# A change to a kernel

A Trainium2 kernel in Tile. Each change is traced through the code before it is run; then its result is given, and at the end why.

## The reference

~~~python
import jax, jax.numpy as jnp
from jax import lax
import numpy as np
D_MODEL = 1024
BATCH = 1
SEQ = 128
DEPTH = 1
DEC_BATCH = 1
DEC_SEQ = 512
PAST_LEN = 128
GRID_W = 64
N_HEADS = 16
N_KV_HEADS = 4
HEAD_DIM = 64
ATT_WIDTH = N_HEADS * HEAD_DIM
KV_WIDTH = N_KV_HEADS * HEAD_DIM
CONV_WIDTH = D_MODEL
CONV_K = 3
D_FF = 2816
Q_BLOCK = 128
ROPE_THETA = 10000.0
AXIS_DIM = HEAD_DIM // 2
N_ADA = 6
EPS = 1e-6
IN_SPLITS = (ATT_WIDTH, KV_WIDTH, KV_WIDTH, CONV_WIDTH, CONV_WIDTH, CONV_WIDTH, D_MODEL, D_MODEL)
IN_WIDTH = 3 * CONV_WIDTH + ATT_WIDTH + 2 * KV_WIDTH + 2 * D_MODEL
kernel_name = "hybrid_diffusion_prefix_gqa_shortconv_step"
def rms_norm(x, g):
    xf = x.astype(jnp.float32)
    y = xf * lax.rsqrt(jnp.mean(xf * xf, axis=-1, keepdims=True) + EPS)
    return (y * g.astype(jnp.float32)).astype(x.dtype)
def dwconv3(x, w):
    xp = jnp.pad(x, ((0, 0), (1, 1), (0, 0)))
    return w[0] * xp[:, :-2] + w[1] * xp[:, 1:-1] + w[2] * xp[:, 2:]
def axial_rope_tables(n):
    rows = n // GRID_W
    row = jnp.repeat(jnp.arange(rows, dtype=jnp.float32), GRID_W)
    col = jnp.tile(jnp.arange(GRID_W, dtype=jnp.float32), rows)
    inv = jnp.power(ROPE_THETA, -jnp.arange(0, AXIS_DIM, 2, dtype=jnp.float32) / AXIS_DIM)
    ang_r = row[:, None] * inv[None, :]
    ang_c = col[:, None] * inv[None, :]
    return (jnp.cos(ang_r), jnp.sin(ang_r), jnp.cos(ang_c), jnp.sin(ang_c))
def _rotate(xh, cos, sin):
    half = xh.shape[-1] // 2
    x1, x2 = xh[..., :half], xh[..., half:]
    c = cos[None, :, None, :]
    s = sin[None, :, None, :]
    return jnp.concatenate([x1 * c - x2 * s, x1 * s + x2 * c], axis=-1)
def apply_axial_rope(x, tabs):
    cr, sr, cc, sc = tabs
    xf = x.astype(jnp.float32)
    out = jnp.concatenate([_rotate(xf[..., :AXIS_DIM], cr, sr), _rotate(xf[..., AXIS_DIM:], cc, sc)], axis=-1)
    return out.astype(x.dtype)
def block_attention(q, k, v):
    B, N, H, D = q.shape
    KV = k.shape[2]
    G = H // KV
    qb_len = Q_BLOCK if N % Q_BLOCK == 0 else N
    nb = N // qb_len
    scale = D ** -0.5
    qb = q.reshape(B, nb, qb_len, KV, G, D).transpose(1, 0, 2, 3, 4, 5)
    def one_block(qblk):
        s = jnp.einsum('bqkgd,btkd->bkgqt', qblk, k).astype(jnp.float32) * scale
        p = jax.nn.softmax(s, axis=-1).astype(v.dtype)
        return jnp.einsum('bkgqt,btkd->bqkgd', p, v)
    o = lax.map(one_block, qb)
    return o.transpose(1, 0, 2, 3, 4, 5).reshape(B, N, H * D)
def mixer(u, p, rope_tabs, ctx_k, ctx_v):
    B, N, _ = u.shape
    z = u @ p["w_in"]
    idx = np.cumsum(np.array(IN_SPLITS))[:-1].tolist()
    q, k, v, b_gate, c_gate, x_in, g_att, g_conv = jnp.split(z, idx, axis=-1)
    q = rms_norm(q.reshape(B, N, N_HEADS, HEAD_DIM), p["q_norm"])
    k = rms_norm(k.reshape(B, N, N_KV_HEADS, HEAD_DIM), p["k_norm"])
    v = v.reshape(B, N, N_KV_HEADS, HEAD_DIM)
    if rope_tabs is None:
        q_used, keys, vals = q, k, v
    else:
        q_used = apply_axial_rope(q, rope_tabs)
        keys = jnp.concatenate([ctx_k.astype(k.dtype), apply_axial_rope(k, rope_tabs)], axis=1)
        vals = jnp.concatenate([ctx_v.astype(v.dtype), v], axis=1)
    att = block_attention(q_used, keys, vals) @ p["w_att_out"]
    conv = (b_gate * dwconv3(c_gate * x_in, p["conv_w"])) @ p["w_conv_out"]
    merged = jax.nn.sigmoid(g_att) * att + jax.nn.sigmoid(g_conv) * conv
    return merged @ p["w_o"], k, v
def conv_ffn(u, p):
    up = dwconv3(u @ p["w_up"], p["conv_ffn"])
    g, val = jnp.split(up, 2, axis=-1)
    return (jax.nn.silu(g) * val) @ p["w_down"]
def trunk_layer(h, ada, p, rope_tabs, ctx_k, ctx_v):
    sh1, sc1, g1, sh2, sc2, g2 = jnp.split(ada, N_ADA, axis=-1)
    u = rms_norm(h, p["g_pre1"]) * (1 + sc1) + sh1
    mo, k, v = mixer(u, p, rope_tabs, ctx_k, ctx_v)
    h = h + g1 * rms_norm(mo, p["g_post1"])
    u = rms_norm(h, p["g_pre2"]) * (1 + sc2) + sh2
    h = h + g2 * rms_norm(conv_ffn(u, p), p["g_post2"])
    return h, k, v
def setup_inputs(seed: int = 0) -> dict:
    key = jax.random.key(seed)
    ks = jax.random.split(key, 24)
    f32 = jnp.float32
    nrm = lambda k, shape, s: (jax.random.normal(k, shape, f32) * s)
    gain = lambda k, shape: 1.0 + 0.05 * jax.random.normal(k, shape, f32)
    return {
        "x_prompt": nrm(ks[0], (BATCH, SEQ, D_MODEL), 1.0),
        "x_sample": nrm(ks[1], (DEC_BATCH, DEC_SEQ, D_MODEL), 1.0),
        "cache_k": nrm(ks[2], (DEC_BATCH, DEPTH, PAST_LEN, N_KV_HEADS, HEAD_DIM), 1.0),
        "cache_v": nrm(ks[3], (DEC_BATCH, DEPTH, PAST_LEN, N_KV_HEADS, HEAD_DIM), 1.0),
        "c": nrm(ks[4], (DEC_BATCH, D_MODEL), 1.0),
        "c_ctx": nrm(ks[5], (D_MODEL,), 1.0),
        "w_ada": nrm(ks[6], (DEPTH, D_MODEL, N_ADA * D_MODEL), 0.5 * D_MODEL ** -0.5),
        "b_ada": nrm(ks[7], (DEPTH, N_ADA * D_MODEL), 0.01),
        "g_pre1": gain(ks[8], (DEPTH, D_MODEL)),
        "g_post1": gain(ks[9], (DEPTH, D_MODEL)),
        "g_pre2": gain(ks[10], (DEPTH, D_MODEL)),
        "g_post2": gain(ks[11], (DEPTH, D_MODEL)),
        "w_in": nrm(ks[12], (DEPTH, D_MODEL, IN_WIDTH), D_MODEL ** -0.5),
        "q_norm": gain(ks[13], (DEPTH, HEAD_DIM)),
        "k_norm": gain(ks[14], (DEPTH, HEAD_DIM)),
        "w_att_out": nrm(ks[15], (DEPTH, ATT_WIDTH, D_MODEL), ATT_WIDTH ** -0.5),
        "conv_w": nrm(ks[16], (DEPTH, CONV_K, CONV_WIDTH), CONV_K ** -0.5),
        "w_conv_out": nrm(ks[17], (DEPTH, CONV_WIDTH, D_MODEL), CONV_WIDTH ** -0.5),
        "w_o": nrm(ks[18], (DEPTH, D_MODEL, D_MODEL), D_MODEL ** -0.5),
        "w_up": nrm(ks[19], (DEPTH, D_MODEL, 2 * D_FF), D_MODEL ** -0.5),
        "conv_ffn": nrm(ks[20], (DEPTH, CONV_K, 2 * D_FF), CONV_K ** -0.5),
        "w_down": nrm(ks[21], (DEPTH, D_FF, D_MODEL), D_FF ** -0.5),
    }
def reference(x_prompt, x_sample, cache_k, cache_v, c, c_ctx, w_ada, b_ada, g_pre1, g_post1, g_pre2, g_post2,
              w_in, q_norm, k_norm, w_att_out, conv_w, w_conv_out, w_o, w_up, conv_ffn, w_down):
    rope_tabs = axial_rope_tables(x_sample.shape[1])
    h_p = x_prompt
    h_s = x_sample
    new_ks = []
    new_vs = []
    for i in range(DEPTH):
        p = {
            "g_pre1": g_pre1[i], "g_post1": g_post1[i], "g_pre2": g_pre2[i], "g_post2": g_post2[i],
            "w_in": w_in[i], "q_norm": q_norm[i], "k_norm": k_norm[i], "w_att_out": w_att_out[i],
            "conv_w": conv_w[i], "w_conv_out": w_conv_out[i], "w_o": w_o[i],
            "w_up": w_up[i], "conv_ffn": conv_ffn[i], "w_down": w_down[i],
        }
        ada_ctx = (jax.nn.silu(c_ctx) @ w_ada[i] + b_ada[i])[None, None, :]
        ada_lat = (jax.nn.silu(c) @ w_ada[i] + b_ada[i])[:, None, :]
        h_p, k_ctx, v_ctx = trunk_layer(h_p, ada_ctx, p, None, None, None)
        new_ks.append(k_ctx)
        new_vs.append(v_ctx)
        h_s, _, _ = trunk_layer(h_s, ada_lat, p, rope_tabs, cache_k[:, i], cache_v[:, i])
    new_k = jnp.stack(new_ks, axis=1)
    new_v = jnp.stack(new_vs, axis=1)
    return (h_p, h_s, new_k, new_v)
_drawn_inputs = setup_inputs
def setup_inputs(seed=0):
    import zlib
    import numpy as np
    out = dict(_drawn_inputs(seed))
    spreads = {}
    factors = {'cache_k': 8.0,
     'cache_v': 8.0,
     'b_ada': 3.529,
     'g_post1': 3.463,
     'g_pre2': 2.903,
     'g_post2': 3.943,
     'q_norm': 8.0}
    for name, (base, spread) in spreads.items():
        noise = np.random.default_rng([zlib.crc32(name.encode()), seed]).standard_normal(out[name].shape)
        drawn = base * np.exp(spread * noise) if base else spread * noise
        out[name] = __import__('jax').numpy.asarray(drawn.astype(out[name].dtype))
    for name, factor in factors.items():
        out[name] = (out[name] * factor).astype(out[name].dtype)
    return out
~~~

## The kernel

This version passes the check below. Parts that the changes do not touch are left out, as marked.

~~~python
import math
from contextlib import ExitStack
import numpy as np
import concourse.bass as bass
import concourse.tile as tile
from concourse import mybir
from concourse.masks import make_identity
from concourse._compat import with_exitstack
F32 = mybir.dt.float32
F32R = mybir.dt.float32r
AF = mybir.ActivationFunctionType
ALU = mybir.AluOpType
AX = mybir.AxisListType
D = 1024
KT = 8
NCTX = 128
NTOK = 640
NT = 5
HD = 64
NH = 16
NKV = 4
DFF = 2816
NJ = DFF // 128
NCOL = 644
HALF = NCOL // 2
# ... lines 26 to 33 left out
ZB = 4
# ... lines 35 to 53 left out
def trunk_layer(ctx, tc, x_prompt, x_sample, cache_k, cache_v, c, c_ctx, w_ada, b_ada, g_pre1, g_post1, g_pre2,
# ... lines 55 to 57 left out
    V, S, G, PE = nc.vector, nc.scalar, nc.gpsimd, nc.tensor
    w_ada, b_ada, w_in, w_o, w_up, w_down = w_ada[0], b_ada[0], w_in[0], w_o[0], w_up[0], w_down[0]
# ... lines 60 to 67 left out
    const = ctx.enter_context(tc.tile_pool(name="const", bufs=1))
    wp = ctx.enter_context(tc.tile_pool(name="wp", bufs=3))
    ra = ctx.enter_context(tc.tile_pool(name="ra", bufs=1))
    dp = ctx.enter_context(tc.tile_pool(name="dp", bufs=1, space=bass.MemoryType.DRAM))
# ... lines 72 to 76 left out
    def nm(s):
        cnt[0] += 1
        return f"{s}_{cnt[0]}"
    def region(pool, tag, shape, dtype, name):
        return pool.tile([128] + shape, dtype, tag=tag, name=name)
# ... lines 82 to 90 left out
    def raw_tile():
        return wp.tile([128, 1024], F32, tag="raw", name=nm("raw"), bufs=3)
    class Unit:
        def __init__(self, parts, n):
            self.parts, self.n = parts, n
        def at(self, k, c0=0, cols=None):
            a = k * self.n + c0
            return tuple(x[:, a:a + (self.n if cols is None else cols)] for x in self.parts)
    def split(raw, eng):
        n = raw.shape[1]
        hi = wp.tile([128, 1024], F32R, tag="whi", name=nm("whi"), bufs=3)
        lo = wp.tile([128, 1024], F32R, tag="wlo", name=nm("wlo"), bufs=3)
        S.activation(hi[:, :n], raw, AF.Copy)
        eng.tensor_tensor(out=lo[:, :n], in0=raw, in1=hi[:, :n].bitcast(F32), op=ALU.subtract)
        return hi, lo
    def fetch(i):
        while len(state["raw"]) < min(i, len(units), state["limit"]):
            w, k0, nk, c0, n = units[len(state["raw"])]
            raw = raw_tile()
            nc.sync.dma_start(raw[:, :nk * n].rearrange("p (k c) -> p k c", c=n),
                              w[k0 * 128:(k0 + nk) * 128, c0:c0 + n].rearrange("(k p) c -> p k c", p=128))
            state["raw"].append(raw)
    def cut_upto(m, eng=V):
        while len(state["cut"]) < min(m, len(units), state["limit"]):
            w, k0, nk, c0, n = units[len(state["cut"])]
            raw = state["raw"][len(state["cut"])]
            state["cut"].append(Unit(split(raw[:, :nk * n], eng), n))
    def next_unit(eng=V):
        i = state["next"]
        state["next"] += 1
        fetch(i + 3)
        cut_upto(i + 2, eng)
        return state["cut"][i]
    def mm3(out, ah, al, bh, bl, start, stop):
        PE.matmul(out, ah, bh, start=start, stop=False)
        PE.matmul(out, ah, bl, start=False, stop=False)
        PE.matmul(out, al, bh, start=False, stop=stop)
# ... lines 128 to 132 left out
    def gemm(xh, xl):
        unit, out = next_unit(), ps2()
# ... lines 135 to 137 left out
    ident = const.tile([128, 128], F32, name="ident")
    make_identity(nc, ident)
    sel = const.tile([128, 32], F32, name="sel")
    V.reduce_sum(sel, ident.rearrange("p (j c) -> p c j", c=32), axis=AX.X)
    mhalf = const.tile([128, 8], F32, name="mhalf")
    G.memset(mhalf, -0.5)
    s32 = const.tile([128, 32 * KT + 30], F32, name="s32")
    G.memset(s32, 0.0)
    svec = s32[:, 0:32 * KT].rearrange("p (k c) -> p k c", c=32)
    feat = const.tile([128, 120], F32, name="feat")
    F_B, F_PRE1, F_POST1, F_PRE2, F_POST2, F_CONV = 16, 64, 72, 80, 88, 96
# ... lines 149 to 154 stand in the diff
    UL = region(ra, "r1", [KT, NTOK], F32R, "UL")
    def rstd_of(ssq, n, inv, pool):
        var = pool.tile([128, n], F32, tag=f"var{n}", name=nm("var"), bufs=NT)
        r = pool.tile([128, n], F32, tag=f"rstd{n}", name=nm("rstd"), bufs=NT)
        G.tensor_scalar(out=var, in0=ssq, scalar1=inv, scalar2=EPS, op0=ALU.mult, op1=ALU.add)
        G.tensor_tensor(out=r, in0=var, in1=mhalf[:, :n], op=ALU.pow)
        return r
    def ada_load(raw, c0):
        nc.sync.dma_start(raw.rearrange("p (k c) -> p k c", c=128), w_ada[:, c0:c0 + 128].rearrange("(k p) c -> p k c", p=128))
    def ada_mm(out, raw, row=0, start=True, stop=True):
        for k in range(KT):
            j = 32 * (k % 4)
            PE.matmul(out[j:j + 32, :], s32[:, 32 * k + 30 - row:32 * k + 62 - row], raw[:, k * 128:(k + 1) * 128], start=start and k < 4,
                      stop=stop and k >= 4, tile_position=(0, j))
# ... lines 169 to 198 stand in the diff
        mrow = pool.tile([64, 128], F32, tag="mrow", name=nm("mrow"), bufs=1)
        V.tensor_copy(mrow[0:m, :], pt[0:m, 0:128])
        nc.sync.dma_start(bct[i0 * 2 * KT:i0 * 2 * KT + m, :], mrow[0:m, :])
# ... lines 202 to 205 left out
    kvp_ = atts.enter_context(tc.tile_pool(name="kv", bufs=1))
    fixed = ctx.enter_context(ExitStack())
    fixed.enter_context(tc.manual_schedule(engines={mybir.EngineType.PE, mybir.EngineType.Activation, mybir.EngineType.DVE}))
    with tc.tile_pool(name="pro", bufs=2) as pro, tc.manual_schedule(engines={mybir.EngineType.SP}):
# ... lines 210 to 212 left out
        for _ in range(WARM):
# ... lines 214 to 253 left out
        xns, rs, xps, pas, es = {}, {}, {}, {}, {}
# ... lines 255 to 417 left out
    AH = region(ra, "r2", [KT, NTOK], F32R, "AH")
    AL = region(ra, "r3", [KT, NTOK], F32R, "AL")
    with tc.tile_pool(name="att", bufs=2) as at:
        def wide(shape, s="pr"):
            return at.tile(shape, F32, tag="pr", name=nm(s), bufs=4)
        def rotate(pz, t, i, out, tm, eng=G):
# ... lines 424 to 434 left out
        def squares(pz):
            sq = at.tile([128, 4, HD], F32, tag="z", name=nm("sq"), bufs=ZB)
            S.activation(sq, pz.rearrange("p (h d) -> p h d", d=HD), AF.Square)
            return sq
        def factors(sq, rstd):
            ssq = at.tile([128, 4], F32, tag="ssq", name=nm("ssq"), bufs=NT)
            V.reduce_sum(ssq, sq, axis=AX.X)
            G.tensor_scalar(out=ssq, in0=ssq, scalar1=1.0 / HD, scalar2=EPS, op0=ALU.mult, op1=ALU.add)
            G.tensor_tensor(out=rstd, in0=ssq, in1=mhalf[:, :4], op=ALU.pow)
        QH, QL, rq, qfs = {}, {}, {}, {}
        def q_begin(g):
            rq[g] = at.tile([128, NT, 4], F32, tag="rq", name=nm("rq"), bufs=2)
            QH[g], QL[g] = (at.tile([128, 2, NTOK], F32R, tag=x, name=nm(x), bufs=2) for x in ("QH", "QL"))
# ... lines 448 to 450 left out
                mm3(pz, UH[:, k, sl], UL[:, k, sl], *state["cut"][KT + 2 * g + k // 4].at(k % 4), k == 0, k == KT - 1)
        def q_rotate(pz, g, t, eng=G):
# ... lines 453 to 458 stand in the diff
                PE.transpose(p[:, i * 128:(i + 1) * 128], qfs[g, t][:, 2 * i:2 * i + 2].rearrange("p h d -> p (h d)"), ident)
            src = p[:, 0:256].rearrange("p (i c) -> p i c", i=2)
            qh, ql = (x[g][:, :, t * 128:(t + 1) * 128] for x in (QH, QL))
            S.activation(qh, src, AF.Copy)
            def low():
                V.tensor_tensor(out=ql, in0=src, in1=qh.bitcast(F32), op=ALU.subtract)
            return low
        def q_turn_both(g):
# ... lines 467 to 471 left out
            src = p.rearrange("p (t i c) -> p i t c", t=2, c=128)[:, 0:2]
            qh, ql = (x[g][:, :, 0:256].rearrange("p i (t c) -> p i t c", t=2) for x in (QH, QL))
            def parts():
                S.activation(qh, src, AF.Copy)
                V.tensor_tensor(out=ql, in0=src, in1=qh.bitcast(F32), op=ALU.subtract)
            return parts
        def scores(outs, g, pi, qs, kh, kl, ks):
            for n, (kk, q) in enumerate(((kh, QH[g]), (kl, QH[g]), (kh, QL[g]))):
                for h in range(2):
                    rows = slice(64 * h, 64 * h + 64)
                    PE.matmul(outs[h], q[rows, pi, qs], kk[rows, g, ks], start=n == 0, stop=n == 2, tile_position=(64 * h, 0))
# ... lines 483 to 494 stand in the diff
                kind, i = ring[at_ring[0]]
                if kind == "a":
# ... lines 497 to 500 left out
                at_ring[0] += 1
        def ring_used(n):
            at_ring[1] += n
            ring_load(at_ring[1] + 3)
# ... lines 505 to 551 left out
        PT = {}
        def small(tag, n=1, bufs=4):
            return at.tile([128, n], F32, tag=tag, name=nm(tag), bufs=bufs)
        def cut_hi(i):
            raw = state["raw"][i]
            hi, lo = (wp.tile([128, 1024], F32R, tag=x, name=nm(x), bufs=3) for x in ("whi", "wlo"))
# ... lines 558 to 564 left out
        class Step:
            def __init__(self, g, place=None):
# ... lines 567 to 574 left out
                else:
                    qh, pi, qi = place
                    q0 = NCTX + qh * 256 + qi * 128
                    both = [ps2(), ps2()]
                    for b0, b1 in BLKS:
                        scores([x[:, OFF + b0:OFF + b1] for x in both], g, pi, slice(q0, q0 + 128), KH, KL, slice(b0, b1))
                    self.sc = [x[:, OFF:OFF + NTOK] for x in both]
            def most(self, h):
# ... lines 583 to 602 stand in the diff
                pr, sm = wide([128, NTOK]), small("sm")
                S.activation(pr, self.sc[h], AF.Exp, bias=mx, scale=rs, accum_out=sm)
                self.pr[h] = (pr, sm)
            def shares(self, h):
                if self.ctx:
                    V.reciprocal(self.sm, self.sm)
                    G.tensor_tensor(out=self.pr, in0=self.pr, in1=self.sm.unsqueeze(2).broadcast_to((128, 4, 128)), op=ALU.mult)
                    return
                pr, sm = self.pr[h]
                V.reciprocal(sm, sm)
                G.tensor_tensor(out=pr, in0=pr, in1=sm.broadcast_to((128, NTOK)), op=ALU.mult)
                self.pr[h] = pr
            def turned(self, h):
                p = ps2()
                if self.ctx:
                    for i in range(4):
                        PE.transpose(p[:, i * 128:(i + 1) * 128], self.pr[:, i, :], ident)
                    dst = PT[self.g, "c"] = at.tile([128, 4, 128], F32, tag="PT", name=nm("PT"), bufs=3)
                    return lambda: S.activation(dst, p[:, 0:512].rearrange("p (h c) -> p h c", c=128), AF.Copy)
                qh, pi, qi = self.place
                for k in range(5):
                    PE.transpose(p[:, k * 128:(k + 1) * 128], self.pr[h][:, k * 128:(k + 1) * 128], ident)
                if qi == 0:
                    PT[self.g, qh, pi, h] = at.tile([128, 5, 256], F32, tag="PT", name=nm("PT"), bufs=3)
                dst = PT[self.g, qh, pi, h][:, :, qi * 128:(qi + 1) * 128]
                src = p[:, 0:640].rearrange("p (k c) -> p k c", c=128)
                return lambda v=False: V.tensor_copy(dst, src) if v else S.activation(dst, src, AF.Copy)
        def values(g, pair=None):
            vcol = slice(g * HD, (g + 1) * HD)
            pv = ps1()
            if pair is None:
                pt = PT.pop((g, "c"))
                for h in range(4):
                    o = 64 * (h % 2)
                    PE.matmul(pv[o:o + 64, (h // 2) * 128:(h // 2) * 128 + 128], VV[:, 5, vcol], pt[:, h, :], start=True, stop=True,
                              tile_position=(0, o))
# ... lines 639 to 702 left out
        last.exps(0)
        last.shares(0)
        def third(pz=pz):
# ... lines 706 to 712 stand in the diff
        CUTS = {(0, 1): 10, (0, 2): 11, (0, 8): 12, (1, 2): 13, (1, 8): 14, (2, 2): 15, (2, 8): 16, (3, 6): 17}
        for g in range(NKV):
            if g and g + 1 < NKV:
                q_begin(g + 1)
            for i in range(0 if g else 1, 9):
# ... lines 718 to 725 left out
                if i == 2:
                    hi, lo = values(g)
# ... lines 728 to 739 left out
                qt = None
                if g + 1 < NKV and i in (3, 5, 7):
                    qt = (g + 1, (i - 3) // 2)
                elif i == 0 or i == (2 if g else 1):
                    qt = (g, 3 if i == 0 else 4)
                blk = (i - 3) // 2 if g + 1 == NKV and i in (3, 5, 7) else None
                if i in (4, 6, 8) or (i == 1 and g):
                    hi, lo = values(*((g - 1, 3) if i == 1 else (g, (i - 4) // 2)))
# ... lines 748 to 768 left out
                if second:
                    qt = (0, 4)
# ... lines 771 to 779 left out
                if (g, i) in CUTS:
# ... lines 781 to 783 left out
                    elif i == 2:
                        low2 += halves
                        low2.append(lambda low=low: low(0, 512))
                        halves = [lambda low=low: low(512, 1024)]
                    else:
                        end.append(low)
# ... lines 790 to 792 left out
                    f()
                for f in after2:
                    f()
# ... lines 796 to 802 stand in the diff
                    f()
                if qt and not start:
# ... lines 805 to 811 stand in the diff
                        rotation()
# ... lines 813 to 819 stand in the diff
            b0, b1 = BLKS[blk]
            for k in ks:
                mm3(gate1[:, OFF + b0:OFF + b1], *state["cut"][17].at(k), UH[:, k, b0:b1], UL[:, k, b0:b1], k == 0, k == KT - 1)
        fetch(20)
        gate1_part(0, range(4))
        ada2_fold(acc)
# ... lines 826 to 831 left out
        hi, lo = values(NKV - 1, 3)
        hi()
        lo()
        gate1_part(1, range(4, KT))
    atts.close()
    rb = ctx.enter_context(tc.tile_pool(name="rb", bufs=1))
    MA = region(rb, "r4", [KT, NTOK], F32, "MA")
# ... lines 839 to 844 stand in the diff
    def bank(i):
        if i >= 2 and len(pools) == 1:
            early.close()
            pools.append(ctx.enter_context(tc.tile_pool(name="pb", bufs=1, space=bass.MemoryType.PSUM)))
        return pools[i >= 2].tile([128, 512], F32, tag=f"b{i}", name=nm(f"b{i}"))
    cut, raws, pair, TT = {}, {}, {}, {}
    def hi_of(key, raw, to=None):
        n = raw.shape[1]
        if to is None:
            to = tuple(wp.tile([128, 1024], F32R, tag=x, name=nm(x), bufs=3)[:, :n] for x in ("whi", "wlo"))
        cut[key] = (raw, *to)
        S.activation(to[0], raw, AF.Copy)
    def lo_of(key):
        raw, hi, lo = cut[key]
        V.tensor_tensor(out=lo, in0=raw, in1=hi.bitcast(F32), op=ALU.subtract)
    def block(out, key, half, right, start, stop):
        _, hi, lo = cut[key]
# ... lines 862 to 868 left out
    def temp(tag):
        return sm_.tile([128, HALF], F32, tag=tag, name=nm(tag), bufs=1)
# ... lines 871 to 874 left out
        V.tensor_tensor(out=dst, in0=pair[j][b], in1=pair.pop((j, tag)), op=ALU.add)
    def minus(out, a, b):
        V.tensor_tensor(out=out, in0=a, in1=b, op=ALU.subtract)
    def minus_both(out, a, b):
        V.scalar_tensor_tensor(out=out, in0=a, scalar=-1.0, in1=b, op0=ALU.mult, op1=ALU.subtract)
    RIGHT = {"A11": "B11", "A12": "B21", "S2": "T2", "S1": "T1", "S3": "T3", "S4": "B22", "A22": "T4"}
    PLACE = {"A11": (0, 0), "A12": (0, 1), "S1": (1, 0), "S2": (1, 1), "S3": (2, 0), "S4": (2, 1), "A22": (3, 0)}
    HT = NTOK // 2
    WA = rb.tile([128, 4 * NTOK], F32, tag="r7a", name="WA")
    WB = rb.tile([128, 3328], F32, tag="r7b", name="WB")
    MS = WB[:, 2 * NTOK:2 * NTOK + 2048]
    ROWS = [WA[:, i * NTOK:(i + 1) * NTOK] for i in range(4)] + [WB[:, i * NTOK:(i + 1) * NTOK] for i in range(4)]
# ... lines 887 to 898 stand in the diff
    def right_of(name, x):
        hi, lo = TT["m" + name]
        S.activation(hi, x, AF.Copy)
        V.tensor_tensor(out=lo, in0=x, in1=hi.bitcast(F32), op=ALU.subtract)
    making = [
        lambda: whole(Xa, "B11"), lambda: whole(Xb, "B12"), lambda: minus(Xa, Xa, Xb), lambda: whole(Xc, "B22"),
        lambda: right_of("T1", Xa), lambda: minus(Xb, Xc, Xb), lambda: minus_both(Xc, Xa, Xc), lambda: right_of("T3", Xb),
        lambda: whole(Xd, "B21"), lambda: right_of("T2", Xc), lambda: minus_both(Xd, Xc, Xd), lambda: right_of("T4", Xd)]
    def plain_gemm(n, hi, lo, xh, xl):
# ... lines 908 to 923 left out
        raw = raws[key] = raw_tile()
# ... lines 925 to 934 left out
        def add(out, a, b):
            V.tensor_tensor(out=out, in0=a, in1=b, op=ALU.add)
# ... lines 937 to 941 left out
        src = {0: raws["m", m, 0], 1: MS[:, 0:1024], 2: MS[:, 1024:2048], 3: raws["m", m, 1][:, 512:1024]}[part]
# ... lines 943 to 999 left out
    def mix_last(m):
        S.activation(mrows(m)[1][:, 0:HT], pair["m", m][0], AF.Copy)
    def times(out, a, b, sign=1.0):
        if sign == 1.0:
# ... lines 1004 to 1018 stand in the diff
            lo_of(("m", 0, 0))
            adds[1]()
# ... lines 1021 to 1023 left out
        outs = plain_gemm(j, *unit.parts, AH, AL)
        for out, (b0, b1) in zip(outs, BLKS):
            if j < 2:
                times(MA[:, j, b0:b1], out, MA[:, KT - 2 + j, b0:b1])
# ... lines 1028 to 1034 stand in the diff
        return [feat[:, F_CONV + d * KT + i:F_CONV + d * KT + i + 1] for d in range(3)]
    def conv_tap(y, p, i, d):
        w = taps_of(i)[d]
        for a, b in SEGS:
            o, r = ((a + 1, b), (a, b - 1))[:: 1 if d == 0 else -1]
            V.scalar_tensor_tensor(out=y[:, o[0]:o[1]], in0=p[:, r[0]:r[1]], scalar=w, in1=y[:, o[0]:o[1]], op0=ALU.mult, op1=ALU.add)
    def sigma(x, sign=1.0):
        S.activation(x, x, AF.Sigmoid, scale=sign)
    def b_hi(i, x):
        S.activation(BH[:, i, :], x, AF.Copy)
    def b_lo(i, x):
        minus(BL[:, i, :], x, BH[:, i, :].bitcast(F32))
    for m, (x, i) in enumerate(PAIRS):
# ... lines 1048 to 1050 left out
        before = PAIRS[m - 1] if m else (None, None)
        e, o = 2 * before[1] if m else 0, 2 * before[1] + 1 if m else 0
        if before[0] in ("GA", "GC"):
            r0, r1 = mrows(m - 1)
# ... lines 1055 to 1059 left out
        elif before[0] == "X":
            c0, c1, y0, y1 = ROWS[:4]
# ... lines 1062 to 1068 left out
        elif before[0] == "B":
            c0, c1, y0, y1, b0, b1 = ROWS[:6]
# ... lines 1071 to 1078 left out
    MH = [region(rb, f"r5{x}", [4, NTOK], F32R, f"MH{x}") for x in "ab"]
    ML = [region(rb, f"r6{x}", [4, NTOK], F32R, f"ML{x}") for x in "ab"]
    units += [(w_o, 2 * q, 2, 0, 512) for q in range(4)]
# ... lines 1082 to 1087 stand in the diff
        else:
            cut_upto(state["next"] + 1)
        if j + 3 < KT:
# ... lines 1091 to 1096 stand in the diff
        for out, (b0, b1) in zip(outs, BLKS):
            times(sg[:, b0:b1], out, sg[:, b0:b1])
        V.tensor_tensor(out=sg, in0=sg, in1=MA[:, j, :], op=ALU.add)
        mh, ml = MH[j // 4][:, j % 4, :], ML[j // 4][:, j % 4, :]
        S.activation(mh, sg, AF.Copy)
        minus(ml, sg, mh.bitcast(F32))
    WR = region(ra, "r3", [5, D], F32, "WR")
    TX = region(rb, "r4", [5, D], F32, "TX")
    r7 = [rb.tile([128, n], F32, tag=f"r7{x}", name=f"UF{x}") for n, x in ((4 * NCOL, "a"), (3328, "b"))]
    UFS = [x[:, 0:4 * NCOL].rearrange("p (k c) -> p k c", c=NCOL) for x in r7]
    rows3 = r7[1][:, 4 * NCOL:4 * NCOL + 256].rearrange("p (i c) -> p i c", i=2)
# ... lines 1108 to 1118 stand in the diff
        TT[name] = (z[:, 0], z[:, 1])
    def lent(name):
        return tuple(x.rearrange("p k c -> p (k c)")[:, :1024] for x in TT[name])
    def right_hi(name, src, a=0, b=HALF):
        S.activation(TT[name][0][:, :, a:b], QUAD[src][:, :, a:b], AF.Copy)
    def right_lo(name, src, a=0, b=HALF):
        V.tensor_tensor(out=TT[name][1][:, :, a:b], in0=QUAD[src][:, :, a:b], in1=TT[name][0][:, :, a:b].bitcast(F32), op=ALU.subtract)
    def bload(dst, which, row):
        r0 = (which * 2 + row) * KT
        nc.sync.dma_start(dst.rearrange("p (f c) -> p f c", c=128),
# ... lines 1129 to 1141 left out
        V.tensor_scalar(out=neg, in0=neg, scalar1=-1.0, scalar2=None, op0=ALU.mult)
# ... lines 1143 to 1146 left out
        G.tensor_scalar(out=ssq[t][:, 0:1], in0=ssq[t][:, 0:1], scalar1=D * EPS, scalar2=None, op0=ALU.add)
    def scaled(t, i):
        cs = slice(i * 512, (i + 1) * 512)
        V.tensor_tensor(out=TX[:, 2 + t % 2, cs], in0=(PA, PB)[i][t], in1=WR[:, 1 if t == 0 else 0, cs], op=ALU.mult)
# ... lines 1151 to 1156 left out
        G.tensor_tensor(out=r, in0=r, in1=mhalf[:, 0:1], op=ALU.pow)
# ... lines 1158 to 1162 left out
        V.scalar_tensor_tensor(out=h, in0=TX[:, 2 + t % 2, :], scalar=roots[t], in1=h, op0=ALU.mult, op1=ALU.add)
# ... lines 1164 to 1168 left out
        V.tensor_scalar(out=TX[:, t % 2, :], in0=WR[:, 2 + t % 3, :], scalar1=roots[t], scalar2=None, op0=ALU.mult)
# ... lines 1170 to 1178 left out
        c0 = 1 if t == 0 else 2 + t * 128
# ... lines 1180 to 1215 left out
        dst = crows(j)[i][:, tok * HALF:(tok + 1) * HALF]
        S.activation(dst, plain_out[j, tok, i], AF.Copy, scale=(1.0, -1.0)[i])
# ... lines 1218 to 1254 left out
        V.tensor_tensor(out=ys[0], in0=ys[0], in1=ys[1], op=ALU.mult)
# ... lines 1256 to 1260 left out
    def act_lo(j, eng=V):
        ys, parts = acts(j)
        eng.tensor_tensor(out=parts[1], in0=ys[0], in1=parts[0].bitcast(F32), op=ALU.subtract)
# ... lines 1264 to 1266 left out
            raw = dn["raw"][q] = raw_tile()
# ... lines 1268 to 1273 left out
    def down_lo(q, eng=V):
        hi, lo = (room["wd"][:, i, :] for i in range(2))
        eng.tensor_tensor(out=lo, in0=dn["raw"][q], in1=hi.bitcast(F32), op=ALU.subtract)
    def wd_step(pm, t, act, w, start, stop):
        c0 = 0 if t == 0 else 1 + t * 128
# ... lines 1279 to 1371 left out
        raw = raws["o", q] = raw_tile()
# ... lines 1373 to 1378 left out
    for q in range(4):
        us.append(next_unit())
        if q == 0:
# ... lines 1382 to 1385 left out
            half_cut(3, lent("T3"))
        elif q == 1:
            half_load(0)
            half_cut(0)
        elif q == 2:
            half_load(1)
            plain_load(0, 0)
            plain_load(0, 1)
            ffn_taps(bank(7))
# ... lines 1395 to 1404 stand in the diff
            for k in (2 * q, 2 * q + 1):
                sl = slice(t * 128, (t + 1) * 128)
                mm3(PA[t], MH[k // 4][:, k % 4, sl], ML[k // 4][:, k % 4, sl], *us[q].at(k % 2), k == 0, k == KT - 1)
    KORDER = (0, 1, 2, 3, 6, 7, 4, 5)
    def wo_step(t, i):
        k = KORDER[i]
        sl = slice(t * 128, (t + 1) * 128)
        if i == 0:
            PB[t] = bank(5 + t % 3)
        mm3(PB[t], MH[k // 4][:, k % 4, sl], ML[k // 4][:, k % 4, sl], *half[k // 2].at(k % 2), i == 0, i == KT - 1)
    half_cut(2)
    for t in range(NT):
        sq_a(t)
# ... lines 1418 to 1423 stand in the diff
            normed(t - 2)
        sq_b(t - 1)
# ... lines 1426 to 1428 left out
                wo_step(t, k)
        if t == NT:
# ... lines 1431 to 1436 stand in the diff
        for k in (2,):
            if t < NT:
# ... lines 1439 to 1538 left out
    JK = rb.tile([128, 2, 512], F32, tag="r5b", name="JK")
# ... lines 1540 to 1558 left out
        V.tensor_tensor(out=EX[:, t, cs], in0=pm, in1=G2[:, row, cs], op=ALU.mult)
# ... lines 1560 to 1564 left out
        G.tensor_tensor(out=second, in0=second, in1=first, op=ALU.add)
        G.tensor_tensor(out=second, in0=second, in1=mhalf[:, 0:1], op=ALU.pow)
# ... lines 1567 to 1639 left out
def kernel(**inputs):
# ... lines 1641 to 1650 left out
    for name, a in arrays.items():
        args.append(nc.dram_tensor(name, a.shape, _mybir.dt.from_np(a.dtype), kind="ExternalInput").ap())
    for i, (shape, dtype) in enumerate(_OUTS):
        dt = _mybir.dt.from_np(_np.dtype(dtype))
        args.append(nc.dram_tensor(f"out_{i}_dram", shape, dt, kind="ExternalOutput").ap())
# ... lines 1656 to 1659 left out
~~~

## The check

Each version is built for the chip and then run in the instruction-level simulator with its race detector on. The run must end, and the outputs must be finite and agree with the reference within bounds. A version can fail by a data race, a semaphore race, a deadlock, NaN or inf, wrong values, a read of memory that it has not written, or a refusal by the build. The simulator fills memory that was never written with NaN and refuses most reads of bytes that still belong to an earlier tile. Tile gives a tile its slot at its first write; tiles of one tag take their slots in the order in which the code first writes them, while other ready work may be reordered; a deadlock over slots is found when the kernel is built.

## Change 1, to the kernel above

~~~diff
--- before.py
+++ after.py
@@ -149,6 +149,7 @@
     scsh = const.tile([128, KT, 4], F32, name="scsh")
     mod = const.tile([128, 4, 2, KT], F32, name="mod")
     bct = dp.tile([64, 128], F32, name="bct")
+    srow = dp.tile([4, D], F32, name="srow")
     hd = dp.tile([NT, 128, D], F32, name="hd")
     actd = dp.tile([NJ, 128, NACT], F32, name="actd")
     UH = region(ra, "r0", [KT, NTOK], F32R, "UH")
@@ -169,30 +170,44 @@
     ada_raw = {}
     def ada2_load(i):
         ada_raw[i] = raw_tile()
-        ada_load(ada_raw[i], (2, 4, 3, 5)[i // KT] * D + (i % KT) * 128)
+        ada_load(ada_raw[i], 5 * D + i * 128)
     def ada2_mm(i, p=None):
         p = (ps1() if p is None else p)[:, 0:128]
         for n in range(2):
-            ada_mm(p, ada_raw[2 * i + n], 2 * ((2 * i + n) % 16), n == 0, n == 1)
+            ada_mm(p, ada_raw[2 * i + n], 2 * (2 * i + n), n == 0, n == 1)
         return p
     def ada2_keep(i, p, acc):
-        a = acc[:, i // KT * 128:i // KT * 128 + 128]
-        if i % KT == 0:
-            V.tensor_copy(a, p)
+        if i == 0:
+            V.tensor_copy(acc, p)
         else:
-            V.tensor_tensor(out=a, in0=a, in1=p, op=ALU.add)
+            V.tensor_tensor(out=acc, in0=acc, in1=p, op=ALU.add)
+    def finished(which, src):
+        b = F_B + (2, 4, 3, 5)[which] * KT
+        V.tensor_tensor(out=mod[:, which], in0=src, in1=feat[:, b:b + KT].unsqueeze(1).broadcast_to((128, 2, KT)), op=ALU.add)
+        if which != 2:
+            gn = (F_POST1, F_PRE2, None, F_POST2)[which]
+            V.tensor_tensor(out=mod[:, which], in0=mod[:, which], in1=feat[:, gn:gn + KT].unsqueeze(1).broadcast_to((128, 2, KT)),
+                            op=ALU.mult)
     def ada2_fold(acc):
         p = ps1()
-        for i in range(2):
-            PE.matmul(p[:, 32 * i:32 * i + 32], acc[:, i * 128:(i + 1) * 128], sel, start=True, stop=True)
-        for which in range(4):
-            src = p[:, 16 * which:16 * which + 16].rearrange("p (f r) -> p r f", r=2)
-            b = F_B + (2, 4, 3, 5)[which] * KT
-            V.tensor_tensor(out=mod[:, which], in0=src, in1=feat[:, b:b + KT].unsqueeze(1).broadcast_to((128, 2, KT)), op=ALU.add)
-            if which != 2:
-                gn = (F_POST1, F_PRE2, None, F_POST2)[which]
-                V.tensor_tensor(out=mod[:, which], in0=mod[:, which], in1=feat[:, gn:gn + KT].unsqueeze(1).broadcast_to((128, 2, KT)),
-                                op=ALU.mult)
+        PE.matmul(p[:, 0:32], acc, sel, start=True, stop=True)
+        finished(3, p[:, 0:16].rearrange("p (f r) -> p r f", r=2))
+    def row_term(accs, raw, k):
+        for v in range(2):
+            s = s32[:, 32 * k + 30 + v:32 * k + 31 + v]
+            if k == 0:
+                S.activation(accs[v], raw, AF.Copy, scale=s)
+            else:
+                V.scalar_tensor_tensor(out=accs[v], in0=raw, scalar=s, in1=accs[v], op0=ALU.mult, op1=ALU.add)
+    def row_fold(p, accs):
+        for v in range(2):
+            for j in range(4):
+                PE.matmul(p[32 * j:32 * j + 32, 256 * v:256 * v + 256], ones, accs[v][:, 256 * j:256 * j + 256], start=True, stop=True,
+                          tile_position=(0, 32 * j))
+    def quarters(x):
+        return x.rearrange("v (j c) -> j v c", c=256)
+    def row_load_ada(dst, which, k):
+        nc.sync.dma_start(dst, w_ada[k * 128:(k + 1) * 128, which * D:(which + 1) * D])
     def mod_rows(i0, n, pool, pt):
         m = n * 2 * KT
         PE.transpose(pt[0:m, 0:128], mod[:, i0:i0 + n].rearrange("p i r f -> p (i r f)"), ident)
@@ -453,6 +468,11 @@
             tm = at.tile([128, 4, HD], F32, tag="z", name=nm("zt"), bufs=ZB)
             qf = qfs[g, t] = at.tile([128, 4, HD], F32, tag="qf", name=nm("qf"), bufs=2)
             rotate(pz, t, 0, qf, tm, eng)
+        even = set()
+        def q_even(sq, g, t):
+            factors(sq, rq[g][:, t, :])
+            G.tensor_tensor(out=qfs[g, t], in0=qfs[g, t], in1=rq[g][:, t, :].unsqueeze(2).broadcast_to((128, 4, HD)), op=ALU.mult)
+            even.add((g, t))
         def q_turn(g, t, p=None):
             p = ps1() if p is None else p
             for i in range(2):
@@ -483,12 +503,11 @@
         q_begin(0)
         next_unit()
         next_unit()
-        acc = both[1].rearrange("p a d -> p (a d)")[:, 0:256]
+        acc = both[1].rearrange("p a d -> p (a d)")[:, 0:128]
         def ada_raws(a, b):
             return [("a", i) for i in range(2 * a, 2 * b)]
-        ring = ada_raws(0, 1) + [("u", 10), ("u", 11)] + ada_raws(1, 4) + [("u", 12)] + ada_raws(4, 5) + [("u", 13)] + ada_raws(5, 8)
-        ring += [("u", 14)] + ada_raws(8, 9) + [("u", 15)] + ada_raws(9, 12) + [("u", 16)] + ada_raws(12, 15) + [("u", 17)]
-        ring += ada_raws(15, 16) + [("u", 18)]
+        ring = ada_raws(0, 1) + [("u", 10), ("u", 11)] + ada_raws(1, 2) + [("u", 12), ("u", 13)] + ada_raws(2, 3)
+        ring += [("u", 14), ("u", 15)] + ada_raws(3, 4) + [("u", 16), ("u", 17), ("u", 18)]
         at_ring = [0, 0]
         def ring_load(upto):
             while at_ring[0] < min(upto, len(ring)):
@@ -583,20 +602,25 @@
                 if self.ctx:
                     self.mx = small("mxc", 4, 1)
                     V.tensor_reduce(out=self.mx.rearrange("p (i h) -> p i h", h=2), in_=self.sc, axis=AX.X, op=ALU.max, negate=True)
-                    V.tensor_tensor(out=self.mx, in0=self.mx, in1=rq[self.g][:, 0, :], op=ALU.mult)
+                    self.rs = [1.0] * 4
+                    if (self.g, 0) not in even:
+                        V.tensor_tensor(out=self.mx, in0=self.mx, in1=rq[self.g][:, 0, :], op=ALU.mult)
+                        self.rs = [rq[self.g][:, 0, i:i + 1] for i in range(4)]
                     return
                 qh, pi, qi = self.place
                 mx = small("mx")
                 V.tensor_reduce(out=mx, in_=self.sc[h], axis=AX.X, op=ALU.max, negate=True)
-                rs = rq[self.g][:, 1 + 2 * qh + qi, 2 * pi + h:2 * pi + h + 1]
-                V.tensor_tensor(out=mx, in0=mx, in1=rs, op=ALU.mult)
+                t, rs = 1 + 2 * qh + qi, 1.0
+                if (self.g, t) not in even:
+                    rs = rq[self.g][:, t, 2 * pi + h:2 * pi + h + 1]
+                    V.tensor_tensor(out=mx, in0=mx, in1=rs, op=ALU.mult)
                 self.pr[h] = (mx, rs)
             def exps(self, h):
                 if self.ctx:
                     pr, self.sm = at.tile([128, 4, 128], F32, tag="pr", name=nm("pr"), bufs=4), small("smc", 4, 1)
                     for i in range(4):
                         S.activation(pr[:, i, :], self.sc[:, i // 2, i % 2, :], AF.Exp, bias=self.mx[:, i:i + 1],
-                                     scale=rq[self.g][:, 0, i:i + 1], accum_out=self.sm[:, i:i + 1])
+                                     scale=self.rs[i], accum_out=self.sm[:, i:i + 1])
                     self.pr = pr
                     return
                 mx, rs = self.pr[h]
@@ -706,7 +730,7 @@
             q_factors(2)
             q_rotate(pz, 0, 3)
             sq = squares(pz)
-            after2.append(lambda: factors(sq, rq[0][:, 3, :]))
+            after2.append(lambda: q_even(sq, 0, 3))
         after1, after2 = [], []
         n_ada, halves = 1, []
         q_begin(1)
@@ -796,7 +820,7 @@
                 if not last.ctx and not second:
                     last.turned(1)()
                 after1, after2 = [], []
-                if i in (4, 6, 8) or (i == 1 and g):
+                if i == 6 and g < 3:
                     ada_use(n_ada)()
                     n_ada += 1
                 for f in end:
@@ -805,7 +829,7 @@
                     def rotation(pz=pz, qt=qt):
                         q_rotate(pz, *qt)
                         sq = squares(pz)
-                        after2.append(lambda: factors(sq, rq[qt[0]][:, qt[1], :]))
+                        after2.append(lambda: q_even(sq, *qt))
                     if i == 2:
                         after1.append(rotation)
                     else:
@@ -813,7 +837,7 @@
                 if blk is not None:
                     S.activation(gate0[:, c0:c1], pz, AF.Copy)
                 last = st
-        assert 2 * n_ada == 4 * KT and at_ring[0] == len(ring)
+        assert 2 * n_ada == KT and at_ring[0] == len(ring)
         state["limit"], state["next"] = 1 << 20, 18
         gate1 = ps2()
         def gate1_part(blk, ks):
@@ -839,6 +863,8 @@
     S.activation(MA[:, KT - 2, :], gate0, AF.Sigmoid)
     gates.close()
     sm_ = ctx.enter_context(tc.tile_pool(name="sm", bufs=2))
+    ones = sm_.tile([128, 32], F32, name="ones", bufs=1)
+    G.memset(ones, 1.0)
     S.activation(MA[:, KT - 1, :], gate1[:, OFF:OFF + NTOK], AF.Sigmoid)
     single.close()
     pools = [ctx.enter_context(tc.tile_pool(name="pa", bufs=1, side="right", space=bass.MemoryType.PSUM))]
@@ -887,12 +913,22 @@
     for i in range(2):
         for h in range(2):
             TT[f"mB{i + 1}{h + 1}"] = tuple(x[:, 4 * i:4 * i + 4, h * HT:(h + 1) * HT] for x in (UH, UL))
-    for name, tag in (("T1", "r5a"), ("T2", "r5b"), ("T3", "r6a"), ("T4", "r6b")):
+    def turned_sum(name, tag):
         z = rb.tile([128, 2, 4, HT], F32R, tag=tag, name=f"M{name}")
         TT["m" + name] = (z[:, 0], z[:, 1])
+    for name, tag in (("T1", "r5a"), ("T2", "r5b"), ("T3", "r6a")):
+        turned_sum(name, tag)
+    GR = rb.tile([128, 2, D], F32, tag="r6b", name="GR")
+    GACC = [MS[:, v * D:(v + 1) * D] for v in range(2)]
+    row_load_ada(GR[:, 0, :], 2, 0)
+    row_load_ada(GR[:, 1, :], 2, 1)
+    def gate_term(k):
+        row_term(GACC, GR[:, k % 2, :], k)
+        if k + 2 < KT:
+            row_load_ada(GR[:, k % 2, :], 2, k + 2)
     def quad(x, i):
         return x[:, i * 4 * HT:(i + 1) * 4 * HT].rearrange("p (k c) -> p k c", k=4)
-    Xa, Xb, Xc, Xd = quad(WA, 0), quad(WA, 1), quad(WB, 0), quad(WB, 1)
+    Xa, Xb, Xc, Xd = quad(WA, 0), quad(WA, 1), quad(WB, 0), quad(WA, 0)
     def whole(out, name):
         hi, lo = TT["m" + name]
         V.tensor_tensor(out=out, in0=hi.bitcast(F32), in1=lo.bitcast(F32), op=ALU.add)
@@ -1004,15 +1040,32 @@
             V.tensor_tensor(out=out, in0=a, in1=b, op=ALU.mult)
         else:
             V.scalar_tensor_tensor(out=out, in0=a, scalar=sign, in1=b, op0=ALU.mult, op1=ALU.mult)
+    MAKE_AT = (0, 0, 1, 1, 2, 2, 3, 3, 4, 5, 6, 7)
+    GATE_AT = (1, 1, 2, 3, 4, 5, 5, 6)
     for j in range(KT):
         unit = next_unit()
         if j == 6:
             for n in range(3):
                 mload(n)
-        if j < 6:
-            for f in making[2 * j:2 * j + 2]:
+        if j == 7:
+            turned_sum("T4", "r6b")
+        for i, f in enumerate(making):
+            if MAKE_AT[i] == j:
                 f()
-        elif j == 7:
+        for k in range(KT):
+            if GATE_AT[k] == j:
+                gate_term(k)
+        if j == 5:
+            nc.sync.dma_start(WA[0:128:32, 1280:1536], b_ada[2 * D:3 * D].rearrange("(j c) -> j c", c=256))
+            nc.sync.dma_start(WA[0:128:32, 1536:1792], g_post1[0].rearrange("(j c) -> j c", c=256))
+        if j == 7:
+            pg = bank(3)
+            row_fold(pg, GACC)
+            grow = WA[:, 1792:2304].rearrange("p (v c) -> p v c", v=2)
+            bias, gain = (WA[:, c:c + 256].unsqueeze(1).broadcast_to((128, 2, 256)) for c in (1280, 1536))
+            V.tensor_tensor(out=grow, in0=pg.rearrange("p (v c) -> p v c", v=2), in1=bias, op=ALU.add)
+            V.scalar_tensor_tensor(out=grow, in0=grow, scalar=D ** 0.5, in1=gain, op0=ALU.mult, op1=ALU.mult)
+            nc.sync.dma_start(quarters(bct[0:2 * KT, :].rearrange("(v f) c -> v (f c)", v=2)), grow[0:128:32])
             adds = msums(0)
             adds[0]()
             mhi(0, 0)
@@ -1028,7 +1081,7 @@
             else:
                 S.activation(MA[:, j, b0:b1], out, AF.Copy)
         if j == 0:
-            mod_rows(0, 4, sm_, bank(7))
+            mod_rows(3, 1, sm_, bank(7))
     BH = region(ra, "r2", [KT, NTOK], F32R, "BH")
     BL = region(ra, "r3", [KT, NTOK], F32R, "BL")
     def taps_of(i):
@@ -1082,6 +1135,28 @@
     mix_last(NP - 1)
     sigma(ROWS[6])
     sigma(ROWS[7], -1.0)
+    SR = region(ra, "r1", [5, D], F32, "SR")
+    SA = region(ra, "r0", [5, D], F32, "SA")
+    ROOMS = [SR[:, i, :] for i in range(5)] + [SA[:, 4, :]]
+    TERMS = [(n, k) for n in range(2) for k in range(KT)]
+    told = [0, 0]
+    def mod_loads(upto):
+        while told[0] < min(upto, len(TERMS)):
+            n, k = TERMS[told[0]]
+            row_load_ada(ROOMS[told[0] % 6], (4, 3)[n], k)
+            told[0] += 1
+    def mod_terms(count):
+        for _ in range(count):
+            n, k = TERMS[told[1]]
+            row_term([SA[:, 2 * n + v, :] for v in range(2)], ROOMS[told[1] % 6], k)
+            told[1] += 1
+            mod_loads(told[1] + 6)
+    def mod_rows_of(n, p):
+        accs = [SA[:, 2 * n + v, :] for v in range(2)]
+        row_fold(p, accs)
+        S.activation(accs[0][:, 0:512], p, AF.Copy)
+        nc.sync.dma_start(quarters(srow[2 * n:2 * n + 2, :]), accs[0][0:128:32, 0:512].rearrange("p (v c) -> p v c", v=2))
+    mod_loads(6)
     for j in range(KT):
         if j + 1 < KT:
             vcut(j + 1)
@@ -1091,6 +1166,7 @@
             mload(2 * NP + j + 3)
         else:
             fetch(state["next"] + min(j - 4, 2))
+        mod_terms((0, 1, 1, 2, 1, 1, 2, 1)[j])
         _, hi, lo = cut["v", j]
         outs = plain_gemm(j + 2, hi, lo, BH, BL)
         sg = ROWS[j]
@@ -1108,11 +1184,11 @@
     for a, b in ((0, 1), (NCTX + 1, NCTX + 2), (NCOL - 2, NCOL)):
         for x in UFS:
             G.memset(x[:, :, a:b], 0.0)
-    ZB0 = ra.tile([128, 4, 4, HALF], F32R, tag="r0", name="ZB0")
-    ZB1 = ra.tile([128, 4, 4, HALF], F32R, tag="r1", name="ZB1")
-    ZB2 = ra.tile([128, 4, 4, HALF], F32R, tag="r2", name="ZB2")
-    for i, (z, a) in {"B11": (ZB0, 0), "B21": (ZB0, 2), "B22": (ZB1, 0), "T2": (ZB1, 2), "T1": (ZB2, 0), "T3": (ZB2, 2)}.items():
-        TT[i] = (z[:, a], z[:, a + 1])
+    def room_for(tag, one, two):
+        z = ra.tile([128, 4, 4, HALF], F32R, tag=tag, name=f"ZB{tag}")
+        for i, name in enumerate((one, two)):
+            TT[name] = (z[:, 2 * i], z[:, 2 * i + 1])
+    room_for("r2", "T1", "T3")
     QUAD = {f"{i + 1}{j + 1}": UFS[i][:, :, j * HALF:(j + 1) * HALF] for i in range(2) for j in range(2)}
     def late_right(name, tag):
         z = rb.tile([128, 2, 4, HALF], F32R, tag=tag, name=f"Z{name}")
@@ -1395,10 +1471,14 @@
         else:
             half_cut(1)
             half_load(2)
+            room_for("r1", "B22", "T2")
             for i, name in ((0, "T2"), (1, "T1")):
                 hi_of((0, i), raws[0, i], lent(name))
                 lo_of((0, i))
                 plain_load(1, i)
+        mod_terms((2, 2, 3, 0)[q])
+        if q == 0:
+            mod_rows_of(0, bank(5))
         for t in range(NT):
             if q == 0:
                 PA[t] = bank(t)
@@ -1418,6 +1498,10 @@
     scaled(0, 0)
     for k in range(KT):
         wo_step(0, k)
+    mod_rows_of(1, bank(7))
+    srows = sm_.tile([64, 128], F32, tag="mrow", name=nm("srows"), bufs=1)[0:32, :]
+    nc.sync.dma_start(srows, srow.rearrange("r (f c) -> (r f) c", c=128))
+    room_for("r0", "B11", "B21")
     b11, b12, b21, b22 = (QUAD[x] for x in ("11", "12", "21", "22"))
     for t in range(1, NT + 1):
         if t >= 2 and t != 4:
@@ -1431,6 +1515,11 @@
             hi_of((1, 0), raws[1, 0])
             plain(0, 0, 0, 0)
         residual(t - 1)
+        if t == 2:
+            pf = bank(5)
+            PE.transpose(pf[:, 0:32], srows, ident[0:32, 0:32])
+            for n in range(2):
+                finished(1 + n, pf[:, 16 * n:16 * n + 16].rearrange("p (r f) -> p r f", r=2))
         if t >= 2:
             turn2(t - 2, 0)
             modulated(t - 2, 0)
~~~

### Trace

1. Hunks in order.
   - New DRAM tile `srow` [4, 1024].
   - `ada2_*` now covers chunk 5 only; `finished`, `row_term`, `row_fold`, `quarters` and `row_load_ada` are new.
   - `q_even` scales `qfs` by `rq`; the set `even` is read in `most`.
   - `acc` is 128 columns and `ring` is shorter; `ada_use` runs at `i == 6 and g < 3`.
   - `ones` [128, 32] comes from `sm_`.
   - `GR` takes tag r6b ahead of T4, `GACC` lies over `MS`, and `Xd` moves onto `Xa`'s columns.
   - The w_att_out loop gets `MAKE_AT`, `GATE_AT`, DMAs into `WA`, and a fold in bank(3).
   - `mod_rows(3, 1)` replaces `mod_rows(0, 4)`.
   - `SR` (r1) and `SA` (r0) carry 16 terms; `ZB0/1/2` become `room_for`.
   - Banks 5 and 7 hold folds, `srows` has tag mrow, and `pf` is bank(5) at t == 2.

2. Is the shortened `ada2` algebra whole? For `row = 2*(2i+n)`, 2i+n is 0..7, so rows are 0..14. The window `s32[:, 32*k+30-row : ...]` puts columns 32k+30 and 32k+31 at output rows row and row+1. `acc` rows are 32j+row, and `sel` sums the four j groups. The fold gives columns 0..15 ordered (f r), which is what `finished(3, p[:, 0:16]...)` unpacks. `if i == 0` copies [128,128] into `acc`, now 128 wide.

3. Does the ring agree with its uses? Uses in order: ada 0, cut 10 (0,1), cut 11 (0,2), ada 1 (0,6), cut 12 (0,8), cut 13 (1,2), ada 2 (1,6), 14 (1,8), 15 (2,2), ada 3 (2,6), 16 (2,8), 17 (3,6). The ring reads a0 a0 u10 u11 a1 a1 u12 u13 a2 a2 u14 u15 a3 a3 u16 u17 u18, the same order, length 17. `n_ada` goes 1 to 4, so `2 * n_ada == KT` holds. With one ring use per raw, 16 uses plus 3 exceed 17, so all entries load.

4. Does scaling q early change the scores? A row of scores times a positive rstd equals scores of the scaled row. For an even tile, bias is -max and scale is 1.0; for the others the old path runs. Group 0 tiles 0 to 2 are not added by the printed `q_even` calls. The multiply must be issued before `q_turn`'s transposes, and the flag set before the tile's `most`. `after2` runs one iteration after the rotation, or in the same pass when the rotation came through `after1`. The calls of `q_turn` for these tiles are in lines left out. A transpose issued before the multiply would lose the scale; the printed lines show no such order.

5. Is `q_even` legal? It runs on GpSimd with `qfs` and `rq` both in SBUF, and `broadcast_to((128, 4, HD))` has the shape of `qfs`. The preceding `factors` writes `rq` on the same engine. The Trainium skill warns that consecutive Pool instructions are no barrier between cores, but here each core reads only its own partitions, and Tile adds the waits.

6. `row_term`: columns 32k+30+v reach 32*7+31 = 255, inside `s32`, and they are the silu columns of step 2. After eight terms, partition p holds the sum over k of s times w. `row_fold` multiplies by `ones`, putting quarter j in partitions 32j..32j+31, with v at columns 256v. That is 512 fp32, one bank. Does the second v's start damage the first? The skill's PSUM page says a first matmul clears written bits over bank and quadrant, not data; nothing accumulates afterwards, so v = 0 survives. Different column tiles write different quadrants.

7. `Xd` over `Xa`: making 6 (`minus_both(Xc, Xa, Xc)`) is Xa's last read, at j = 3. Making 8 writes Xd at j = 4; 10 and 11 read it at 6 and 7. No overlap of lives.

8. `GACC` over `MS` is `WB` columns 1280..3327; Xc ends at 1280. Terms run at j = 1,1,2,3,4,5,5,6. `gate_term(k)` reloads its room only after reading it. `row_fold(pg, GACC)` precedes `adds[0]()` in j = 7.

9. r6b: `GR` is 8192 bytes and T4 is 2*4*320*4 = 10240, so the tag does not grow. GR's last read is k = 7 at j = 6; `turned_sum("T4", "r6b")` is at j = 7 and making 11 follows. No later access to GR exists, so the slot can pass.

10. `WA` columns 1280..2303 are Xb's, last read by making 7 at j = 3. The DMAs at j = 5 fill partitions 0, 32, 64, 96. Do the 128-partition adds read unwritten bytes elsewhere? Xb was written on all partitions, so the rest is finite leftover, and only `grow[0:128:32]` leaves. The DMA steps dim 0, where the skill says a DMA takes its partition.

11. Row order: `bct[0:16]` viewed as [2, 1024] and split to (j, v, c) matches `grow`, giving rows (r f) as before. `mod_rows(3, 1)` writes rows 48..63. Rows 16..47 stay unwritten; `bload` row numbers are in calls left out, but only the two gates are row multiplied in printed lines (WR, G2). The gate's sqrt(D) agrees with `D * EPS` added to an undivided sum; feat's own scaling is left out.

12. `SR`, `SA`: 5*1024*4 = 20480 = 8*640*4, equal to UL and UH, whose readers are the merge blocks before. Terms per v-step sum to 9, then 2+2+3 = 7, total 16. Term t uses room t%6, and load t+6 follows term t. `mod_rows_of(0)` comes after 11 terms, needing 8. The r1 `room_for` at q = 3 comes after term 16; `SR` has no later reader. The r0 one follows `mod_rows_of(1)`, SA's last use. `lent("T2")` is called after its room exists, and T1, T3 sit in r2 from the old place.

13. Banks: `mod_rows_of(0, bank(5))` sits beside PA in 0..4. `mod_rows_of(1, bank(7))` ends before PB[2]. Does `pf = bank(5)` strand PB[0]? `residual(0)`, at t = 1, needs both halves of `scaled(0, ·)`, so PB[0]'s reads come earlier; PB[3] takes bank 5 at t = 3. No circular slot wait appears.

14. `srow` rows 2n+v become `pf` columns 16n+8r+f, matching "p (r f)". n = 0 is chunk 4 (`which` 1) and n = 1 is chunk 3 (`which` 2). `finished` stands before `modulated(0, 0)`. `ones` adds 128 bytes, and `mrow` already has 64 rows.

15. Weighing: no certain fault was found. The riskiest new access is q's in-place scale against its transpose, whose order is not printed; wrong values would follow if it were reversed. The riskiest printed reuse is r1, closed by `mod_terms((2, 2, 3, 0)[q])`, which ends the terms at q = 2. The expectation is a pass.

Verdict before the run: it passes the check (chance of passing: 77 in 100).

### Result

The version passed the check.

## Why change 1 passed

A near version gave wrong values:

~~~text
output 0 (1, 128, 1024): relative error 1.175e+00 (under 2e-2 is asked for); farthest at (0, 122, 149): -20.728750228881836 for 7.334033489227295
output 1 (1, 512, 1024): relative error 1.730e+00 (under 2e-2 is asked for); farthest at (0, 242, 608): -31.13812828063965 for 1.3340040445327759
output 2 (1, 1, 128, 4, 64): relative error 5.189e-07 (under 2e-2 is asked for); farthest at (0, 0, 11, 2, 38): -0.042796000838279724 for -0.04279923439025879
output 3 (1, 1, 128, 4, 64): relative error 5.495e-07 (under 2e-2 is asked for); farthest at (0, 0, 22, 1, 19): 2.6997830867767334 for 2.69978666305542
~~~

From that version to this one (the hunks that bear on the fault; 13 others are left out):

~~~diff
--- before.py
+++ after.py
@@ -923,5 +929,5 @@
     def quad(x, i):
         return x[:, i * 4 * HT:(i + 1) * 4 * HT].rearrange("p (k c) -> p k c", k=4)
-    Xa, Xb, Xc, Xd = quad(WA, 0), quad(WA, 1), quad(WB, 0), quad(WB, 1)
+    Xa, Xb, Xc, Xd = quad(WA, 0), quad(WA, 1), quad(WB, 0), quad(WA, 0)
     def whole(out, name):
         hi, lo = TT["m" + name]
@@ -1035,11 +1041,12 @@
         else:
             V.scalar_tensor_tensor(out=out, in0=a, scalar=sign, in1=b, op0=ALU.mult, op1=ALU.mult)
-    MAKE_AT = (0, 0, 1, 1, 2, 3, 3, 4, 5, 5, 6, 6)
-    GATE_AT = (0, 1, 2, 2, 3, 4, 4, 5)
+    MAKE_AT = (0, 0, 1, 1, 2, 2, 3, 3, 4, 5, 6, 7)
+    GATE_AT = (1, 1, 2, 3, 4, 5, 5, 6)
     for j in range(KT):
-        unit = next_unit(None)
+        unit = next_unit()
         if j == 6:
             for n in range(3):
                 mload(n)
+        if j == 7:
             turned_sum("T4", "r6b")
         for i, f in enumerate(making):
@@ -1050,12 +1057,13 @@
                 gate_term(k)
         if j == 5:
-            nc.sync.dma_start(WA[0:128:32, 0:256], b_ada[2 * D:3 * D].rearrange("(j c) -> j c", c=256))
-            nc.sync.dma_start(WA[0:128:32, 256:512], g_post1[0].rearrange("(j c) -> j c", c=256))
+            nc.sync.dma_start(WA[0:128:32, 1280:1536], b_ada[2 * D:3 * D].rearrange("(j c) -> j c", c=256))
+            nc.sync.dma_start(WA[0:128:32, 1536:1792], g_post1[0].rearrange("(j c) -> j c", c=256))
         if j == 7:
             pg = bank(3)
             row_fold(pg, GACC)
-            grow = WA[:, 512:1024].rearrange("p (v c) -> p v c", v=2)
-            for src, c0, op in ((pg.rearrange("p (v c) -> p v c", v=2), 0, ALU.add), (grow, 256, ALU.mult)):
-                V.tensor_tensor(out=grow, in0=src, in1=WA[:, c0:c0 + 256].unsqueeze(1).broadcast_to((128, 2, 256)), op=op)
+            grow = WA[:, 1792:2304].rearrange("p (v c) -> p v c", v=2)
+            bias, gain = (WA[:, c:c + 256].unsqueeze(1).broadcast_to((128, 2, 256)) for c in (1280, 1536))
+            V.tensor_tensor(out=grow, in0=pg.rearrange("p (v c) -> p v c", v=2), in1=bias, op=ALU.add)
+            V.scalar_tensor_tensor(out=grow, in0=grow, scalar=D ** 0.5, in1=gain, op0=ALU.mult, op1=ALU.mult)
             nc.sync.dma_start(quarters(bct[0:2 * KT, :].rearrange("(v f) c -> v (f c)", v=2)), grow[0:128:32])
             adds = msums(0)
~~~

The easiest place to break is the attention-gate row kept in `MS`. `GACC` covers `WB` columns 1280 to 3327 and must survive from its first term until `row_fold(pg, GACC)` at j = 7. `Xd = quad(WA, 0)` keeps the sums away from it: `Xa` is last read at j = 3 and `Xd` is first written at j = 4.

The near version had `quad(WB, 1)`, columns 1280 to 2559: all of `GACC[0]` and 256 columns of `GACC[1]`. At j = 5, making 8 wrote B21 there. `gate_term(7)` then added to it, and making 10 read the mixture for T4. Tile orders these accesses, so the result is finite wrong values, not a race.

That version also formed `grow` without `D ** 0.5`. `ssq` gets `D * EPS`, an undivided sum, so a gain loaded raw from `g_post1` leaves the gate 32 times too small.

Outputs 0 and 1 fail and outputs 2 and 3 agree to about 5e-7, which fits: k and v precede the gate. The message does not separate the two faults; each alone is likely enough (not run). The deciding rule, that a buffer must hold its sum until its last reader, comes from the code.

On a chip. No chip run of this version is shown, and a pass in the simulator leaves that open.

The trace in hindsight. The forecast was right. Steps 7 and 8 decided it: `Xd`'s lifetime over `Xa`, and `GACC` alone beyond column 1280. Step 11 tied `D ** 0.5` to the undivided sum. The ring has 17 entries for 16 uses, the terms are 9 + 7 = 16, GR takes 8192 of 10240 bytes, and SR takes 20480.

Step 4 rested on left-out `q_turn` calls; the pass settles for the simulator that the scale reaches those transposes. Step 11 left `bload`'s rows 16 to 47 and `feat`'s scaling open; the pass settles both. Step 13's claim on `scaled(0, ·)` partly rests on left-out lines. Step 15 ranked r1 and the q scale as riskiest; the near run's fault lay at `Xd`, `GACC` and the gain factor.

To carry over. When an accumulator is laid over part of a scratch buffer, list every other view of those columns with its loop trips until the last read. When a gain is reloaded raw, check which constant factor the normalisation expects it to carry.
